# A change to a kernel

A Trainium2 kernel in Tile. Each change is traced through the code before it is run; then its result is given, and at the end why.

## The inputs

From the reference program:

~~~python
D_MODEL = 1024
BATCH = 1
SEQ = 1024
DEPTH = 2
CHUNK = 64
N_META = 16
EPS = 1e-6
GLA_HEADS = 4
GLA_DV = D_MODEL // 2 // GLA_HEADS
GLA_DK = GLA_DV // 2
GLA_LOWRANK = 16
GLA_TAU = 16.0
FOX_DH = 64
FOX_HEADS = D_MODEL // 2 // FOX_DH
Q_BLOCK = 128
FORGET_BIAS_INIT = 4.0
D_FF = 128 * (-(-8 * D_MODEL // (3 * 128)))
CONV_W = 3
GLA_WIDTH = GLA_HEADS * GLA_DV
FOX_WIDTH = FOX_HEADS * FOX_DH
MIX_WIDTH = GLA_WIDTH + FOX_WIDTH
IN_SIZES = (GLA_HEADS * GLA_DK, GLA_HEADS * GLA_DK, GLA_WIDTH, GLA_WIDTH, GLA_LOWRANK,
            FOX_WIDTH, FOX_WIDTH, FOX_WIDTH, FOX_HEADS)
N_IN = sum(IN_SIZES)
kernel_name = "hymba_style_gla_fox_convffn_streaming"
_drawn_inputs = setup_inputs
def setup_inputs(seed: int = 0) -> dict:
    key = jax.random.key(seed)
    ks = jax.random.split(key, 16)
    def nrm(k, shape, scale):
        return jax.random.normal(k, shape, jnp.float32) * scale
    return {
        'x': nrm(ks[0], (BATCH, SEQ, D_MODEL), 1.0),
        'meta_tokens': nrm(ks[1], (N_META, D_MODEL), 1.0),
        'attn_norm': 1.0 + nrm(ks[2], (DEPTH, D_MODEL), 0.02),
        'w_in': nrm(ks[3], (DEPTH, D_MODEL, N_IN), D_MODEL ** -0.5),
        'w_alpha_up': nrm(ks[4], (DEPTH, GLA_LOWRANK, GLA_HEADS * GLA_DK), GLA_LOWRANK ** -0.5),
        'b_alpha': nrm(ks[5], (DEPTH, GLA_HEADS * GLA_DK), 0.1),
        'b_forget': FORGET_BIAS_INIT + nrm(ks[6], (DEPTH, FOX_HEADS), 0.5),
        'gla_norm': 1.0 + nrm(ks[7], (DEPTH, GLA_WIDTH), 0.02),
        'fox_norm': 1.0 + nrm(ks[8], (DEPTH, FOX_WIDTH), 0.02),
        'w_out': nrm(ks[9], (DEPTH, MIX_WIDTH, D_MODEL), MIX_WIDTH ** -0.5),
        'ffn_norm': 1.0 + nrm(ks[10], (DEPTH, D_MODEL), 0.02),
        'w_up': nrm(ks[11], (DEPTH, D_MODEL, 2 * D_FF), D_MODEL ** -0.5),
        'conv_w': nrm(ks[12], (DEPTH, CONV_W, 2 * D_FF), CONV_W ** -0.5),
        'conv_b': nrm(ks[13], (DEPTH, 2 * D_FF), 0.02),
        'w_down': nrm(ks[14], (DEPTH, D_FF, D_MODEL), D_FF ** -0.5),
        'final_norm': 1.0 + nrm(ks[15], (D_MODEL,), 0.02),
    }
def setup_inputs(seed=0):
    import zlib
    import numpy as np
    out = dict(_drawn_inputs(seed))
    spreads = {}
    factors = {'gla_norm': 5.837,
     'fox_norm': 3.224,
     'ffn_norm': 3.241,
     'conv_b': 3.03,
     'final_norm': 2.872}
    for name, (base, spread) in spreads.items():
        noise = np.random.default_rng([zlib.crc32(name.encode()), seed]).standard_normal(out[name].shape)
        drawn = base * np.exp(spread * noise) if base else spread * noise
        out[name] = __import__('jax').numpy.asarray(drawn.astype(out[name].dtype))
    for name, factor in factors.items():
        out[name] = (out[name] * factor).astype(out[name].dtype)
    return out
~~~

## The kernel

This version passes the check below. Parts that the changes do not touch are left out, as marked.

~~~python
from contextlib import ExitStack
import numpy as np
import concourse.bass as bass
import concourse.tile as tile
from concourse import mybir
from concourse._compat import with_exitstack
from concourse.masks import make_identity
F32 = mybir.dt.float32
F32R = mybir.dt.float32r
BF16 = mybir.dt.bfloat16
AF = mybir.ActivationFunctionType
ALU = mybir.AluOpType
AX = mybir.AxisListType
PSUM = bass.MemoryType.PSUM
DRAM = bass.MemoryType.DRAM
D = 1024
SEQ = 1024
DEPTH = 2
META = 16
T = META + SEQ
KD = D // 128
NFF = 22
EPS = 1e-6
BIG = 3.0e38
CH = [(0, 400), (400, 384), (784, 256)]
# ... lines 26 to 28 left out
CTILES = [(0, 4), (4, 7), (7, 9)]
FT, NT, FIRST = 116, 9, 112
CH_FOX = [(0, 344), (344, 348), (692, 348)]
# ... lines 32 to 34 left out
M_GK, M_GQ, M_GV, M_GR, M_REM, M_FQ, M_FK, M_FV, M_WO, M_UP = 0, 2, 4, 8, 12, 13, 17, 21, 25, 33
N_M = M_UP + 2 * NFF
V_AN, V_FN, V_BA, V_CW, V_CB, V_GN, V_XN, V_BF = 0, 8, 16, 18, 150, 194, 198, 202
NV = 203
V_FIN = DEPTH * NV
# ... lines 40 to 42 left out
NSPLIT = 4
class Slots:
# ... lines 45 to 47 left out
    def add(self, pool, n, prefix):
        ids = [(pool, f"{prefix}{i}") for i in range(n)]
        self.free += ids
        return ids
# ... lines 52 to 54 left out
    def get(self, dtype, name, shape=(128, T), first=()):
        id = next((i for i in self.free if i in first), None) or next(i for i in self.free if i not in self.lent)
        self.free.remove(id)
        pool, tag = id
        t = pool.tile(list(shape), dtype, tag=tag, name=name)
        return Slot(t, id)
    def put(self, *slots):
        for s in slots:
            self.free.append(s.id)
# ... lines 64 to 71 left out
    def tile(self, shape, dtype, tag, name):
        pool, bufs = self.tags[tag]
        return pool.tile(shape, dtype, tag=tag, name=name, bufs=bufs)
# ... lines 75 to 80 left out
    def add(self, gen, cost):
        self.q.append(gen)
        self.left += cost
# ... lines 84 to 98 left out
class Kern:
    def __init__(self, ctx, tc, hT0, wm, wd, vec, wau, out):
        self.tc, self.nc, self.ctx = tc, tc.nc, ctx
        self.hT0, self.wm, self.wd, self.wau_d, self.out = hT0, wm, wd, wau, out
        nc = self.nc
        nc.scalar.preload_act_table_set("natural_log_exp_and_others")
        c = ctx.enter_context(tc.tile_pool(name="consts", bufs=1))
# ... lines 106 to 115 left out
        self.wp = ctx.enter_context(tc.tile_pool(name="w", bufs=3))
        self.slots = Slots()
        self.slots.add(ctx.enter_context(tc.tile_pool(name="slots", bufs=1)), NSLOT, "s")
        dp = ctx.enter_context(tc.tile_pool(name="dr", bufs=1, space=DRAM))
# ... lines 120 to 123 left out
        self.actd = [dp.tile([128, T], F32, name=f"actd{j}") for j in range(NFF)]
# ... lines 125 to 127 left out
    def v(self, lyr, off, i=0, rows=slice(None)):
        o = lyr * NV + off + i
        return self.vec[rows, o:o + 1]
    def weights(self, src, slots=None):
        nc = self.nc
        nk = src.shape[1]
# ... lines 134 to 136 left out
        for k0 in range(0, nk, 4):
            n = min(4, nk - k0)
            raw = self.wp.tile([128, 4, 128], F32, tag="raw", name="raw", bufs=4)
            nc.sync.dma_start(raw[:, :n, :], src[:, k0:k0 + n, :])
# ... lines 141 to 145 left out
            nc.scalar.copy(hi[:, :n, :], raw[:, :n, :])
            eng = nc.gpsimd if self.att else nc.vector
            eng.tensor_tensor(out=lo[:, :n, :], in0=raw[:, :n, :], in1=hi[:, :n, :].bitcast(F32), op=ALU.subtract)
# ... lines 149 to 151 left out
    def narrow_weights(self, src):
        nc = self.nc
        parts = []
        for k0 in range(0, src.shape[1], 4):
            raw = self.wp.tile([128, 4, 128], F32, tag="raw", name="raw", bufs=4)
            nc.sync.dma_start(raw[:], src[:, k0:k0 + 4, :])
            both = self.wp.tile([128, 4, 128], F32R, tag="hi", name="both")
            nc.scalar.copy(both[:, :, 0:64], raw[:, :, 0:64])
            nc.vector.tensor_tensor(out=both[:, :, 64:128], in0=raw[:, :, 0:64],
                                    in1=both[:, :, 0:64].bitcast(F32), op=ALU.subtract)
            parts += [both[:, k, :] for k in range(4)]
        return parts
    def stream(self, tiles):
        ahead = None
        for i, (src, f) in enumerate(tiles):
            w = ahead if ahead is not None else self.weights(src)
            ahead = self.weights(tiles[i + 1][0]) if i + 1 < len(tiles) else None
            f(w)
    def mm3(self, ps, w, x, c0, n, first, last, more=False):
# ... lines 171 to 179 left out
    def unit(self, pp, box, src, ks, xs, c0, n, evac, before=None):
        if "w" not in box:
            box["w"] = self.weights(src)
        if before:
            before()
        if not box.get("ahead"):
            box["ahead"] = True
            nxt = box["work"].after(box)
            if nxt is not None and "w" not in nxt:
                nxt["w"] = self.weights(nxt["src"])
        w = box["w"]
        ps = pp.tile([128, 512], F32, tag="mm", name="mm")
# ... lines 192 to 198 left out
    def add_tile(self, work, pp, src, xs, chunks, evac, ks=range(KD), w=None, before=None):
        box = {"src": src, "work": work}
# ... lines 201 to 203 left out
        for j, (c0, n) in enumerate(chunks):
            work.add(self.unit(pp, box, src, ks, xs, c0, n, evac, (before or {}).get(j)), len(ks) * 3 * mm_us(n))
    def dense3(self, pp, w, xs, chunks, evac):
        pss = [pp.tile([128, 512], F32, tag="mm", name="mm") for _ in chunks]
# ... lines 208 to 212 left out
        for (c0, n), ps in zip(chunks, pss):
            evac(ps[:, :n], c0, n)
    def rsqrt(self, out, v, y0, a, pin=False, scale=1.0):
        nc = self.nc
        if pin:
            with self.tc.issue_after(self.preload.ins):
                nc.scalar.activation(y0, v, AF.Ln, scale=scale)
        else:
            nc.scalar.activation(y0, v, AF.Ln, scale=scale)
        nc.scalar.activation(y0, y0, AF.Exp, scale=-0.5)
        nc.vector.scalar_tensor_tensor(out=a, in0=y0, scalar=-0.5 * scale, in1=y0, op0=ALU.mult, op1=ALU.mult)
        nc.vector.tensor_tensor(out=a, in0=a, in1=v, op=ALU.mult)
        nc.vector.scalar_tensor_tensor(out=out, in0=a, scalar=1.5, in1=y0, op0=ALU.add, op1=ALU.mult)
    def norm_begin(self, tp, gain):
        s = self.slots
        return {"x": [(s.get(F32R, f"xh{k}"), s.get(F32R, f"xl{k}")) for k in range(KD)],
                "r": s.get(F32, "r"), "gain": gain, "tp": tp, "done": set(), "fed": set()}
    def norm_feed(self, nm, k, h, c0, n, add=None):
        self.norm_split(nm, k, h, c0, n)
        self.norm_square(nm, h, c0, n, add)
    def norm_split(self, nm, k, h, c0, n):
        nc = self.nc
        if nm["gain"] is not None:
            xh, xl = nm["x"][k]
            nc.scalar.mul(xh[:, c0:c0 + n], h, nm["gain"](k))
            nc.vector.scalar_tensor_tensor(out=xl[:, c0:c0 + n], in0=h, scalar=nm["gain"](k),
                                           in1=xh[:, c0:c0 + n].bitcast(F32), op0=ALU.mult, op1=ALU.subtract)
    def norm_square(self, nm, h, c0, n, add=None):
# ... lines 241 to 243 left out
        acc = nm["r"][:, c0:c0 + n]
        if first:
            nc.scalar.activation(acc, h, AF.Square)
        else:
            sq = nm["tp"].tile([128, 400], F32, tag="sq", name="sq", bufs=2)
            nc.scalar.activation(sq[:, :n], h, AF.Square)
            (add or nc.gpsimd).tensor_tensor(out=acc, in0=acc, in1=sq[:, :n], op=ALU.add)
    def norm_scale(self, nm, pp, c0, n, tag="mm"):
        nc = self.nc
        r = nm["r"][:, c0:c0 + n]
        if c0 not in nm["done"]:
            nm["done"].add(c0)
            ps = pp.tile([128, 512], F32, tag=tag, name="ssq")
# ... lines 257 to 261 left out
            nc.vector.tensor_scalar(out=vv[:, :n], in0=ps[:, :n], scalar1=1.0 / D, scalar2=EPS,
                                    op0=ALU.mult, op1=ALU.add)
            self.rsqrt(r, vv[:, :n], y0[:, :n], a[:, :n], nm.pop("pin", False))
        return r
    def split(self, hi, lo, src, scale=None):
        nc = self.nc
        if scale is None:
            nc.scalar.copy(hi, src)
            nc.vector.tensor_tensor(out=lo, in0=src, in1=hi.bitcast(F32), op=ALU.subtract)
        else:
            nc.scalar.mul(hi, src, scale)
            nc.vector.scalar_tensor_tensor(out=lo, in0=src, scalar=scale, in1=hi.bitcast(F32),
                                           op0=ALU.mult, op1=ALU.subtract)
    def log_sigmoid(self, dst, tmp, x, b, one):
        nc = self.nc
        nc.scalar.activation(tmp, x, AF.Abs, bias=b)
        nc.scalar.activation(tmp, tmp, AF.Exp, scale=-1.0)
        nc.scalar.activation(tmp, tmp, AF.Ln, bias=one)
        nc.vector.tensor_scalar(out=dst, in0=x, scalar1=b, scalar2=0.0, op0=ALU.add, op1=ALU.min)
        nc.vector.tensor_tensor(out=dst, in0=dst, in1=tmp, op=ALU.subtract)
    def head(self, tiles, pp, nm, feed):
        s = self.slots
        held, w, waiting = [], [], []
# ... lines 285 to 289 left out
        for j, (c0, n) in enumerate(CH):
            for t, (src, evac) in enumerate(tiles):
                if j == 0:
                    pair = [s.get(F32R, "wl", (128, KD, 128)) for _ in range(2)] if t else None
                    held += pair or []
                    if t == 0:
                        w.append(feed["w"] if feed else self.narrow_weights(src))
                    else:
                        w.append(self.weights(src, pair))
# ... lines 299 to 328 left out
        s.put(*held)
    def gla_products(self, lyr, p, gp, pp, nm, g):
# ... lines 331 to 333 left out
        g["gk"] = gk = s.get(F32, "gk")
        g["gq"] = gq = s.get(F32, "gq")
        g["gv"] = [s.get(F32, "gv", (128, 8, 128)) for _ in range(2)]
        g["gvm"] = gvm = gp.tile([META, 2, 128], F32, tag="gvm", name="gvm", bufs=2)
        def ev_k(ps, c0, n):
            nc.vector.tensor_tensor(out=gk[:, c0:c0 + n], in0=ps, in1=rs(c0, n), op=ALU.mult)
            if c0 + n == T:
                self.later.append(lambda: self.gla_decay(lyr, p, gp, pp, g))
        def ev_q(ps, c0, n):
            nc.vector.scalar_tensor_tensor(out=gq[:, c0:c0 + n], in0=ps, scalar=0.125, in1=rs(c0, n),
                                           op0=ALU.mult, op1=ALU.mult)
        def ev_v(hh):
            def ev(ps, c0, n):
                vt = gp.tile([128, 400], F32, tag="vt", name="vt", bufs=3)
                nc.vector.tensor_tensor(out=vt[:, :n], in0=ps, in1=rs(c0, n), op=ALU.mult)
                self.later.append(lambda: self.to_natural(pp, vt, c0, n, self.gv_store(g["gv"][hh], gvm, hh)))
            return ev
        W = lambda m: self.wm[lyr, m]
        return [(W(M_GK + p), ev_k), (W(M_GV + 2 * p), ev_v(0)), (W(M_GV + 2 * p + 1), ev_v(1)), (W(M_GQ + p), ev_q)]
    def gv_store(self, gv, gvm, hh):
        nc = self.nc
        def st(t0, nt, src, meta):
            if meta:
                nc.vector.tensor_copy(gvm[:, hh, :], src)
            else:
                nc.scalar.copy(gv[:, t0 - 1:t0 - 1 + nt, :], src)
        return st
    def to_natural(self, pp, src, c0, n, store):
        nc = self.nc
        t0, t1 = CTILES[[c for c, _ in CH].index(c0)]
        tr = pp.tile([128, 4, 128], F32, tag="tr", name="tr")
        off, meta = 0, t0 == 0
        if meta:
            nc.tensor.transpose(tr[0:META, 3, :], src[:, 0:META], self.ident[:])
            off, t0 = META, 1
        for j in range(t1 - t0):
            nc.tensor.transpose(tr[:, j, :], src[:, off + 128 * j:off + 128 * j + 128], self.ident[:])
        store(t0, t1 - t0, tr[:, :t1 - t0, :], False)
        if meta:
            store(0, 1, tr[0:META, 3, :], True)
    def gla_decay(self, lyr, p, gp, pp, g):
        nc = self.nc
        rem, gk = g["rem"], g["gk"]
        A = gp.tile([128, T], F32, tag="A", name="A")
        B = gp.tile([128, T], F32, tag="B", name="B")
        for c0, n in CH:
# ... lines 380 to 382 left out
            self.log_sigmoid(B[:, c0:c0 + n], A[:, c0:c0 + n], z[:, :n], self.v(lyr, V_BA, p),
                             self.ones[:, 0:1])
        nc.vector.tensor_tensor_scan(out=A[:], data0=self.reset[:], data1=B[:], initial=0.0,
                                     op0=ALU.mult, op1=ALU.add)
        Ar = A[:, META:T].rearrange("p (c t) -> p c t", t=64)
        Br = B[:, META:T].rearrange("p (c t) -> p c t", t=64)
        nc.vector.tensor_tensor(out=Br, in0=Ar[:, :, 63:64].to_broadcast([128, 16, 64]), in1=Ar,
                                op=ALU.subtract)
        nc.vector.tensor_tensor(out=B[:, 0:META], in0=A[:, META - 1:META].to_broadcast([128, META]),
                                in1=A[:, 0:META], op=ALU.subtract)
        g["dec"] = dec = gp.tile([128, 16], F32, tag="dec", name="dec", bufs=2)
        nc.scalar.activation(dec[:], Ar[:, :, 63:64].rearrange("p c t -> p (c t)"), AF.Exp, scale=1.0 / 16)
        nc.scalar.activation(B[:], B[:], AF.Exp, scale=1.0 / 16)
        nc.vector.tensor_tensor(out=gk[:, :T], in0=gk[:, :T], in1=B[:], op=ALU.mult)
    def gla_steps(self, lyr, p, gp, pp, g, fill):
# ... lines 398 to 401 left out
        for (c0, n), (t0, t1) in zip([(0, META), (META, 384)] + CH[1:], [(0, 1), (1, 4)] + CTILES[1:]):
            nt = t1 - t0
            rows = META if t0 == 0 else 128
# ... lines 405 to 410 left out
            chunks = [(0, 0, META, None)] if t0 == 0 else \
                [(j, 64 * b, 64 * b + 64, 2 * (t0 - 1 + j) + b) for j in range(nt) for b in range(2)]
# ... lines 413 to 415 left out
            for j, r0, r1, c in chunks:
# ... lines 417 to 420 left out
                for hh in range(2):
                    val = gvm[:, hh, :] if t0 == 0 else gv[hh][r0:r1, t0 - 1 + j, :]
# ... lines 423 to 425 left out
            for u, (j, r0, r1, c) in zip(us, chunks):
# ... lines 427 to 429 left out
                else:
                    nc.vector.scalar_tensor_tensor(out=Sn[:], in0=S[:], scalar=dec[:, c:c + 1],
                                                   in1=u, op0=ALU.mult, op1=ALU.add)
# ... lines 433 to 439 left out
            for hh in range(2):
# ... lines 441 to 445 left out
                nc.vector.tensor_scalar(out=vv[:rows, :nt], in0=vv[:rows, :nt], scalar1=1.0 / 128,
                                        scalar2=EPS, op0=ALU.mult, op1=ALU.add)
# ... lines 448 to 450 left out
                on = gp.tile([128, 3, 128], F32, tag="on", name="on", bufs=2)
                nc.vector.tensor_tensor(out=on[:rows, :nt, :], in0=ps,
                                        in1=y0.unsqueeze(2).to_broadcast([rows, nt, 128]), op=ALU.mult)
                ons.append(on)
            fill(3.0)
            for hh in range(2):
# ... lines 457 to 460 left out
                nc.scalar.mul(og[:, :n], tr[:].rearrange("p a b -> p (a b)")[:, :n],
# ... lines 462 to 464 left out
        self.slots.put(gk, gq, *gv)
    def fox_products(self, lyr, p, work, sp, pp, nm, q):
# ... lines 467 to 470 left out
        q["qA"] = qA = [s.get(F32R, f"qA{e}") for e in range(2)]
        q["kA"] = kA = [s.get(F32R, f"kA{e}") for e in range(2)]
        q["kL"] = kL = [s.get(F32R, f"kL{e}", first=s.lent) for e in range(2)]
        q["V"] = V = [s.get(F32R, f"V{e}", (128, 8, 2, 64)) for e in range(2)]
        q["Vm"] = Vm = self.vmp.tile([FT, 2, 2, 64], F32R, tag="Vm", name="Vm", bufs=2)
        lo, hi = slice(0, 64), slice(64, 128)
        def ev_q(ps, c0, n):
            cs = slice(c0, c0 + n)
            t = sp.tile([128, 400 if self.vt_bufs == 3 else 348], F32, tag="vt", name="qt", bufs=self.vt_bufs)[:, :n]
            nc.vector.scalar_tensor_tensor(out=t, in0=ps, scalar=-0.125, in1=rs(c0, n),
                                           op0=ALU.mult, op1=ALU.mult)
            for e, (own, oth) in enumerate(((lo, hi), (hi, lo))):
                nc.scalar.copy(qA[e][own, cs], t[own])
                nc.gpsimd.tensor_tensor(out=qA[e][oth, cs], in0=t[own], in1=qA[e][own, cs].bitcast(F32),
                                        op=ALU.subtract)
        def ev_k(ps, c0, n):
            cs = slice(c0, c0 + n)
            t = sp.tile([128, 400 if self.vt_bufs == 3 else 348], F32, tag="vt", name="kt", bufs=self.vt_bufs)[:, :n]
            nc.vector.tensor_tensor(out=t, in0=ps, in1=rs(c0, n), op=ALU.mult)
            nc.scalar.copy(kA[0][:, cs], t)
            nc.gpsimd.tensor_tensor(out=kL[0][:, cs], in0=t, in1=kA[0][:, cs].bitcast(F32), op=ALU.subtract)
# ... lines 492 to 495 left out
        def natural(vt, c0, n):
            t0 = 3 * [c for c, _ in CH_FOX].index(c0)
            tr = pp.tile([128, 4, 128], F32, tag="tr", name="tr")
            for j in range(3):
                o = self.start_of(t0 + j) - c0
                nc.tensor.transpose(tr[:FT, j, :], vt[:, o:o + FT], self.ident[:])
            nt = min(3, NT - 1 - t0)
            for e in range(2):
                d = slice(64 * e, 64 * e + 64)
                self.split(V[e][:FT, t0:t0 + nt, 0, :], V[e][:FT, t0:t0 + nt, 1, :], tr[:FT, :nt, d])
                if nt < 3:
                    self.split(Vm[:, e, 0, :], Vm[:, e, 1, :], tr[:FT, 2, d])
        def ev_v(ps, c0, n):
            vt = sp.tile([128, 400 if self.vt_bufs == 3 else 348], F32, tag="vt", name="vt", bufs=self.vt_bufs)
            nc.vector.tensor_tensor(out=vt[:, :n], in0=ps, in1=rs(c0, n), op=ALU.mult)
            self.later.append(lambda: natural(vt, c0, n))
        for m, ev in ((M_FQ + p, ev_q), (M_FK + p, ev_k), (M_FV + p, ev_v)):
            self.add_tile(work, pp, self.wm[lyr, m], xs, CH_FOX, ev)
    def fox_free(self, q):
        self.slots.put(*q["qA"], *q["kA"], *q["kL"], *q["V"])
    def gr_products(self, lyr, h, work, ap, pp, nm, dst=None):
        nc = self.nc
        def ev(ps, c0, n):
# ... lines 519 to 522 left out
            nc.vector.tensor_tensor(out=x, in0=ps, in1=nm["r"][:, c0:c0 + n], op=ALU.mult)
# ... lines 524 to 526 left out
            nc.scalar.activation(e, e, AF.Exp, scale=-1.0)
            nc.scalar.activation(y, e, AF.Ln, bias=self.ones[:, 0:1])
            nc.scalar.activation(y, y, AF.Exp, scale=-1.0)
            nc.vector.tensor_tensor(out=og, in0=x, in1=og, op=ALU.mult)
            nc.vector.scalar_tensor_tensor(out=e, in0=e, scalar=1.0, in1=y, op0=ALU.add, op1=ALU.mult)
            nc.vector.scalar_tensor_tensor(out=y, in0=e, scalar=-2.0, in1=y, op0=ALU.add, op1=ALU.mult)
            to = e if dst is None else dst[:, c0:c0 + n]
            nc.vector.scalar_tensor_tensor(out=to, in0=y, scalar=-1.0, in1=og, op0=ALU.mult, op1=ALU.mult)
            if dst is None:
                nc.gpsimd.dma_start(self.mixd[h][:, c0:c0 + n], e)
        self.add_tile(work, pp, self.wm[lyr, M_GR + h], nm["x"], CH_FOX, ev)
# ... lines 538 to 543 left out
    def fox_scores(self, e, i, q, cb, den, ap, pp):
# ... lines 545 to 550 left out
        for c0, n in SCORES:
# ... lines 552 to 559 left out
            nc.vector.tensor_tensor_reduce(out=S[:rows, :n], in0=S[:rows, :n], in1=cb[:rows, c0:k1],
                                           scale=1.0, scalar=(BIG if ci == 0 else m[:rows, ci - 1:ci]),
# ... lines 562 to 566 left out
        for ci, (S, n) in enumerate(Ss):
# ... lines 568 to 571 left out
            nc.scalar.activation(P[:rows, :n], S[:rows, :n], AF.Exp, scale=-1.0, bias=m[:rows, nch - 1:nch],
# ... lines 573 to 593 left out
    def fox_av(self, e, tiles, q, PT, avs, pp, part):
# ... lines 595 to 610 left out
        if last < 4 * part + 4:
            nc.scalar.copy(avs[:, e, :width], av[:, :width])
    def fox_fold(self, tiles, avs, den, ap, pp):
# ... lines 614 to 623 left out
        nc.scalar.copy(f[:rows, :nt], fo[:rows, :nt, :, 0])
        nc.vector.tensor_tensor(out=f[:rows, :nt], in0=fo[:rows, :nt, :, 1], in1=f[:rows, :nt], op=ALU.add)
        on = sq = ap.tile([128, 2, 2, 64], F32, tag="fon", name="fon", bufs=1)
        nc.scalar.activation(sq[:rows, :nt], f[:rows, :nt], AF.Square)
        vv, d2, y0, a = (ap.tile([128, 2, 2], F32, tag=f"f{x}", name=f"f{x}", bufs=2)[:rows, :nt] for x in "vdya")
        nc.vector.scalar_tensor_tensor(out=d2, in0=den[:rows, :nt], scalar=64.0 * EPS,
                                       in1=den[:rows, :nt], op0=ALU.mult, op1=ALU.mult)
# ... lines 631 to 633 left out
        self.rsqrt(fl(y0), fl(vv), fl(y0), fl(a), scale=1.0 / 64)
        for ti in range(nt):
            nc.vector.tensor_tensor(out=on[:rows, ti], in0=f[:rows, ti],
                                    in1=y0[:, ti, :].unsqueeze(2).to_broadcast([rows, 2, 64]), op=ALU.mult)
        return on
    def fox_store(self, lyr, p, tiles, on, ap, pp, mix):
# ... lines 640 to 652 left out
        nc.scalar.mul(st[:, :n], trf[:, :n], self.v(lyr, V_XN, p))
        nc.gpsimd.dma_start(self.mixd[4 + p][:, c0:c0 + n], st[:, :n])
    def fox(self, lyr, ap, pp, qs, plan, mix3):
# ... lines 656 to 668 left out
        for n in range(len(steps) + 8):
# ... lines 670 to 678 left out
            if n < len(steps):
# ... lines 680 to 683 left out
                if g == 0 and e == 0 and ti == 1:
                    if p:
                        self.slots.put(*cbs[p - 1])
                    cbs[p] = [self.slots.get(F32, "cb") for _ in range(2)]
# ... lines 688 to 710 left out
        self.slots.put(*cbs[3])
# ... lines 712 to 716 left out
    def fox_schedule(self, lyr, at, n, p, e, ti, i, tiles, Ps, st, q, ap, pp, mix3):
        PT = st[e]
        def T_(ci, P):
            def f():
                if ti == len(tiles) - 1 and ci == 0:
                    for key in range(2):
                        PT[key] = ap.tile([FT, 4, 2, 2 * FT], F32R, tag=f"PT{key}", name=f"PT{key}", bufs=1)
# ... lines 724 to 742 left out
            st["on"] = self.fox_fold(tiles, st["avs"], st["den"], ap, pp)
        def store():
            self.fox_store(lyr, p, tiles, st["on"], ap, pp, mix3() if p == 3 else None)
# ... lines 746 to 750 left out
    def attention(self, lyr, nm, hsrc, chunks, feed):
        tc, nc, s = self.tc, self.nc, self.slots
        with tc.tile_pool(name=f"aps{lyr}", bufs=2, space=PSUM, reuse_waits="tile") as pp2, \
                tc.tile_pool(name=f"aps1{lyr}", bufs=1, space=PSUM, reuse_waits="tile") as pp1, \
                tc.tile_pool(name=f"vm{lyr}", bufs=2, reuse_waits="tile") as self.vmp:
            pp = PsumTags({"mm": (pp2, 2), "S": (pp1, 3), "tr": (pp2, 2), "av": (pp1, 1)})
            qs = [{} for _ in range(4)]
            self.vt_bufs = 3
            with tc.tile_pool(name=f"gla{lyr}", bufs=1, reuse_waits="tile") as gp:
                nm["tp"] = gp
                fd = feed(self.wm[lyr, M_REM])
# ... lines 762 to 768 left out
                lc = gp.tile([128, T], F32, tag="A", name="lc")
                lr = slice(32, 40)
                def ev_rem(ps, c0, n):
                    r = self.norm_scale(nm, pp, c0, n)
                    t = gp.tile([40, 400], F32, tag="rt", name="rt", bufs=2)[:, :n]
                    nc.scalar.copy(t, ps[64:104])
                    nc.vector.tensor_tensor(out=t, in0=ps[0:40], in1=t, op=ALU.add)
                    nc.vector.tensor_tensor(out=t, in0=t, in1=r[0:40], op=ALU.mult)
                    nc.scalar.copy(rem[0:16, c0:c0 + n], t[0:16])
                    self.log_sigmoid(rem[lr, c0:c0 + n], lc[lr, c0:c0 + n], t[lr],
                                     self.v(lyr, V_BF, 0, lr), self.ones[lr, 0:1])
                    if c0 + n == T:
                        nc.vector.tensor_tensor_scan(out=lc[lr, :], data0=self.ones[lr, 0:1].to_broadcast([8, T]),
                                                     data1=rem[lr, :], initial=0.0, op0=ALU.mult, op1=ALU.add)
                        nc.gpsimd.dma_start(self.cd[:], lc[lr, :])
                work = Work()
                add = lambda tiles: [self.add_tile(work, pp, src, nm["x"], CH, ev) for src, ev in tiles]
                g = [{"rem": rem}, {"rem": rem}]
                tiles = [(self.wm[lyr, M_REM], ev_rem)] + self.gla_products(lyr, 0, gp, pp, nm, g[0])
# ... lines 788 to 802 left out
            with tc.tile_pool(name=f"att{lyr}", bufs=2, reuse_waits="tile") as ap, \
                    tc.tile_pool(name=f"lent{lyr}", bufs=1, reuse_waits="tile") as lp:
                s.lent = s.add(lp, 2, f"a{lyr}_")
                box = {}
                KORD = (4, 5, 0, 1, 2, 3, 6)
                def plan(p):
# ... lines 809 to 813 left out
                        self.gr_products(lyr, p, w, ap, pp, nm)
                    elif p == 3:
                        land = box["land"] = [s.get(F32, f"h{k}") for k in range(KD - 1)]
                        for k in (4, 5, 0, 1, 2):
                            nc.gpsimd.dma_start(land[k][:, :T], self.mixd[k][:])
                        self.gr_products(lyr, 3, w, ap, pp, nm, land[3])
                    elif p == 4:
                        land = box["land"]
                        for c0, n in reversed(CH):
                            nc.gpsimd.dma_start(land[6][:, c0:c0 + n], self.mixd[6][:, c0:c0 + n])
                        for x in nm["x"]:
                            s.put(*x)
                        s.put(nm["r"])
                        mix = box["mix"] = [(s.get(F32R, f"mh{k}"), s.get(F32R, f"ml{k}")) for k in range(KD)]
                        hT = box["hT"] = land + [s.get(F32, "h7")]
                        ready = self.weights(self.wm[lyr, M_WO])
                        def split(j):
                            c0, n = CH[j]
                            for k in KORD:
                                self.split(mix[k][0][:, c0:c0 + n], mix[k][1][:, c0:c0 + n], land[k][:, c0:c0 + n])
                            for m in range(NSPLIT):
                                nc.gpsimd.dma_start(hT[m][:, c0:c0 + n], hsrc[m][:, c0:c0 + n])
                        split(2)
                        for m in range(NSPLIT):
                            def ev(ps, c0, n, m=m):
                                h = hT[m][:, c0:c0 + n]
                                nc.vector.tensor_tensor(out=h, in0=ps, in1=h, op=ALU.add)
                            first = {} if m else {"w": ready, "before": {0: lambda: split(1), 1: lambda: split(0)}}
                            self.add_tile(w, pp, self.wm[lyr, M_WO + m], mix, chunks[::-1], ev, ks=KORD, **first)
                    return w
                self.fox(lyr, ap, pp, qs, plan, lambda: box["mix"][KD - 1])
            for m in range(NSPLIT, KD):
                nc.sync.dma_start(box["hT"][m][:, chunks[0][0]:T], hsrc[m][:, chunks[0][0]:T])
                s.drop(s.lent)
                s.lent = []
        self.att = False
        return box["mix"], box["hT"]
    def up_operand(self, lyr, j, p, fw, raws, odd):
        nc = self.nc
        if j not in raws:
            u, g = self.wm[lyr, M_UP + 2 * j], self.wm[lyr, M_UP + 2 * j + 1]
            q = raws[j] = {}
            for name, src, k0, own in (("A11", u, 0, True), ("A21", g, 0, False), ("A22", g, 4, False), ("A12", u, 4, True)):
                q[name] = self.wp.tile([128, 4, 128], F32, tag="raw", name="raw", bufs=4) if own else \
                    fw.tile([128, 4, 128], F32, tag="raw2", name="raw2")
                nc.sync.dma_start(q[name][:], src[:, k0:k0 + 4, :])
        q = raws[j]
        def combine(out, a, b, op):
            if out not in q:
                q[out] = fw.tile([128, 4, 128], F32, tag="raw2", name="raw2")
            nc.vector.tensor_tensor(out=q[out][:], in0=q[a][:], in1=q[b][:], op=op)
        if p == 6:
            combine("S1", "A21", "A22", ALU.add)
            combine("S2", "S1", "A11", ALU.subtract)
        elif p == 7:
            combine("A21", "A11", "A21", ALU.subtract)
        elif p == 3:
            combine("A12", "A12", "S2", ALU.subtract)
        src = q[{1: "A11", 2: "A12", 3: "A12", 4: "A22", 5: "S1", 6: "S2", 7: "A21"}[p]]
        pool, x = (fw, "2") if odd else (self.wp, "")
        hi = pool.tile([128, 4, 128], F32R, tag="hi" + x, name="hi", bufs=3)
        lo = pool.tile([128, 4, 128], F32R, tag="lo" + x, name="lo", bufs=3)
        nc.scalar.copy(hi[:], src[:])
        nc.vector.tensor_tensor(out=lo[:], in0=src[:], in1=hi[:].bitcast(F32), op=ALU.subtract)
        return [(hi[:, k, :], lo[:, k, :]) for k in range(4)]
    def ffn_up(self, lyr, mix, hT, pp, fw, halves, o0, during_last):
        nc, s = self.nc, self.slots
        W = halves[2]
# ... lines 882 to 888 stand in the diff
        half_slot = lambda name: s.get(F32, name, (128, 2, 520))
        X = {}
        def operand(x):
            X[x] = [[s.get(F32R, f"x{x}", (128, 2, 520)) for _ in range(2)] for _ in range(2)]
        def put(x, k, src, lo=None):
# ... lines 894 to 934 stand in the diff
                x = hT[m][:, sl[h]]
                nc.vector.tensor_tensor(out=two(x), in0=used(ps), in1=two(x), op=ALU.add)
                nc.gpsimd.dma_start(self.hm[m][:, sl[h]], x)
                if i == 0:
                    nc.scalar.activation(acc[:, sl[h]], x, AF.Square)
                else:
# ... lines 941 to 956 stand in the diff
            s.put(sq, *tmp)
# ... lines 958 to 1000 stand in the diff
            nc.scalar.activation(t[:, o0:T], hb[:, o0:T], AF.Identity, scale=cw(2), bias=self.v(lyr, V_CB, idx))
            for i in (1, 0):
                a = max(o0, 2 - i)
                o = t[:, a:T]
                nc.vector.scalar_tensor_tensor(out=o, in0=hb[:, a - 2 + i:T - 2 + i], scalar=cw(i), in1=o,
                                               op0=ALU.mult, op1=ALU.add)
            s.put(hb)
# ... lines 1008 to 1031 stand in the diff
                if j == NFF - 1:
                    self.preload = self.tc.keep_in_program_order(
                        nc.scalar.preload_act_table_set("natural_log_exp_and_others"))
                nc.vector.tensor_tensor(out=uo, in0=uo, in1=go, op=ALU.mult)
                nc.gpsimd.dma_start(self.actd[j][:, o0:T], uo)
                s.put(u, g)
# ... lines 1038 to 1047 stand in the diff
                before[i]()
# ... lines 1049 to 1055 stand in the diff
                hi_, lo_ = (X[p][e][k // 2].t[:, k % 2, :] for e in range(2))
                for c in range(2):
                    self.mm3(ps[:, c, :n], w[k], (hi_, lo_), c * n, n, first and k == 0, k == 3, not first)
            evacuate(j, p)
            if j == NFF - 1:
                for x in X.pop(p):
                    s.put(*x)
                during_last(p)
    def load_act(self, j, o0, acts):
        nc, s = self.nc, self.slots
        t = s.get(F32, "st")
        nc.sync.dma_start(t[:, o0:T], self.actd[j][:, o0:T])
        ah, al = s.get(F32R, "ah"), s.get(F32R, "al")
        self.split(ah[:, o0:T], al[:, o0:T], t[:, o0:T])
        s.put(t)
        acts[j] = (ah, al)
    def down_tiles(self, lyr, hT, pp, o0, dchunks, acts):
        nc, s = self.nc, self.slots
        def down(i, m):
            g0, ng = FGROUPS[i]
            def f(w):
                def ev(ps, c0, n):
                    h = hT[m][:, c0:c0 + n]
                    nc.vector.tensor_tensor(out=h, in0=ps, in1=h, op=ALU.add)
                self.dense3(pp, w, [acts[j] for j in range(g0, g0 + ng)], dchunks, ev)
                if m == KD - 1:
                    for j in range(g0, g0 + ng):
                        s.put(*acts.pop(j))
                    if i + 2 < len(FGROUPS):
                        a, b = FGROUPS[i + 2]
                        for j in range(a, a + b):
                            self.load_act(j, o0, acts)
            return (self.wd[lyr, m][:, g0:g0 + ng, :], f)
        return [down(i, m) for i in range(len(FGROUPS) - 1) for m in range(KD)]
    def down_last(self, lyr, hT, pp, dchunks, acts, at_end, es):
        nc, s = self.nc, self.slots
        g0, ng = FGROUPS[-1]
        w, held = [], []
        for m in range(KD):
            if m % 2 == 0:
                pair = [s.get(F32R, "wl", (128, 2, 4, 128), es) for _ in range(2)]
# ... lines 1097 to 1100 left out
        for c0, n in dchunks:
            for m in range(KD):
# ... lines 1103 to 1105 left out
                h = hT[m][:, c0:c0 + n]
                nc.vector.tensor_tensor(out=h, in0=ps[:, :n], in1=h, op=ALU.add)
                final = nxt["gain"] is None
# ... lines 1109 to 1111 left out
                elif m == 3 and c0 != dchunks[0][0]:
                    self.norm_scale(nxt, pp, *before)
                    if c0 + n < T:
                        self.final(nxt, hT, pp, *before, pool=4)
            if final and c0 + n == T:
                self.norm_scale(nxt, pp, c0, n)
                self.final(nxt, hT, pp, *before, pool=2)
                self.final(nxt, hT, pp, c0, n)
            before = (c0, n)
        for x in a:
            s.put(*x)
        s.put(*held)
        return nxt
    def final(self, nm, hT, pp, c0, n, pool=3):
        nc = self.nc
        r = self.norm_scale(nm, pp, c0, n)
        gain = lambda k: self.vec[:, V_FIN + k:V_FIN + k + 1]
        on_pool = [k % pool == pool - 1 for k in range(KD)]
        for k in range(KD):
            if on_pool[k]:
                nc.scalar.mul(hT[k][:, c0:c0 + n], hT[k][:, c0:c0 + n], gain(k))
        for k in range(KD):
            t = self.slots.get(F32, "ot")
            h = hT[k][:, c0:c0 + n]
            if on_pool[k]:
                nc.gpsimd.tensor_tensor(out=t[:, :n], in0=h, in1=r, op=ALU.mult)
            else:
                nc.vector.scalar_tensor_tensor(out=t[:, :n], in0=h, scalar=gain(k), in1=r, op0=ALU.mult, op1=ALU.mult)
            (nc.scalar if k % 2 else nc.sync).dma_start(self.out[k, :, c0 - META:c0 - META + n], t[:, :n])
            self.slots.put(t)
    def run(self):
        tc, nc, s = self.tc, self.nc, self.slots
        nm = self.norm_begin(None, lambda k: self.v(0, V_AN, k))
        def feed(src):
            land = [s.get(F32, "hin") for _ in range(KD)]
            part = lambda j, k: (land[k][:, CH[j][0]:sum(CH[j])], *CH[j])
            def load(j):
                c0, n = CH[j]
                for k in range(KD):
                    nc.sync.dma_start(land[k][:, c0:c0 + n], self.hT0[k, :, c0:c0 + n])
            w = self.narrow_weights(src)
            return {"w": w, "load": load,
                    "split": lambda j: [self.norm_split(nm, k, *part(j, k)) for k in range(KD)],
                    "square": lambda j: [self.norm_square(nm, *part(j, k)) for k in range(KD)],
                    "end": lambda: s.put(*land)}
        hsrc = [self.hT0[k] for k in range(KD)]
        for lyr in range(DEPTH):
            last = lyr == DEPTH - 1
            chunks = CH_LAST if last else CH
            mix, hT = self.attention(lyr, nm, hsrc, chunks, feed)
            o0 = CH_OUT[0][0] if last else 0
            dch = CH_OUT if last else CH
            acts, early = {}, {1: 2, 6: 2, 2: 1, 7: 2, 5: 1, 4: 1, 3: 1}
            def during_last(p):
                for _ in range(early[p]):
                    self.load_act(len(acts), o0, acts)
# ... lines 1168 to 1174 stand in the diff
                        tc.tile_pool(name=f"down{lyr}", bufs=1, reuse_waits="tile") as dp:
                    ids += s.add(dp, 4, f"d{lyr}_")
                    hT = [s.get(F32, f"h{k}", first=ids) for k in range(KD)]
                    for k in range(KD):
                        nc.sync.dma_start(hT[k][:, o0:T], self.hm[k][:, o0:T])
                    def at_end():
                        s.drop([i for i in s.free if i in ids])
                        if not last:
                            n = self.norm_begin(dp, lambda k: self.v(lyr + 1, V_AN, k))
                        else:
                            n = {"r": s.get(F32, "r"), "gain": None, "tp": dp, "done": set(), "fed": set()}
                        n["pin"] = True
                        return n
                    self.stream(self.down_tiles(lyr, hT, pp, o0, CH_DOWN if last else CH, acts))
                    nm = self.down_last(lyr, hT, pp, dch, acts, at_end, ids)
                    s.put(*hT)
                    s.drop([i for i in s.free if i in ids])
            hsrc = self.hd
            feed = lambda src: None
@with_exitstack
def kernel_body(ctx: ExitStack, tc: tile.TileContext, hT0, wm, wd, vec, wau, out):
    Kern(ctx, tc, hT0, wm, wd, vec, wau, out).run()
def layout(x, meta_tokens, attn_norm, w_in, w_alpha_up, b_alpha, b_forget, gla_norm, fox_norm, w_out,
           ffn_norm, w_up, conv_w, conv_b, w_down, final_norm):
    hT0 = np.concatenate([meta_tokens, x[0]], axis=0).T.reshape(KD, 128, T)
    gq, gk, gv, gr, glr, fq, fk, fv, ff = np.split(w_in, np.cumsum([256, 256, 512, 512, 16, 512, 512, 512]), axis=2)
    zero = lambda n: np.zeros((DEPTH, D, n), w_in.dtype)
    rem = np.concatenate([glr, zero(16), ff, zero(88)], axis=2)
    up = w_up.reshape(DEPTH, D, 2, NFF, 128).transpose(0, 1, 3, 2, 4).reshape(DEPTH, D, 2 * NFF * 128)
    cols = np.concatenate([gk, gq, gv, gr, rem, fq, fk, fv, w_out, up], axis=2)
    wm = cols.reshape(DEPTH, KD, 128, N_M, 128).transpose(0, 3, 2, 1, 4)
    wd = w_down.reshape(DEPTH, NFF, 128, KD, 128).transpose(0, 3, 2, 1, 4)
    vec = np.zeros((128, V_FIN + 8), w_in.dtype)
    for l in range(DEPTH):
        b = l * NV
        for off, a in ((V_AN, attn_norm[l]), (V_FN, ffn_norm[l]), (V_BA, b_alpha[l]),
                       (V_CW, conv_w[l].reshape(-1)), (V_CB, conv_b[l]), (V_GN, gla_norm[l]),
# ... lines 1212 to 1217 left out
    return {"hT0": hT0, "wm": wm, "wd": wd, "vec": vec, "wau": wau}
# ... lines 1219 to 1237 left out
~~~

## The check

Each version is built for the chip and then run in the instruction-level simulator with its race detector on. The run must end, and the outputs must be finite and agree with the reference within bounds. A version can fail by a data race, a semaphore race, a deadlock, NaN or inf, wrong values, a read of memory that it has not written, or a refusal by the build. The simulator fills memory that was never written with NaN and refuses most reads of bytes that still belong to an earlier tile. Tile gives a tile its slot at its first write; tiles of one tag take their slots in the order in which the code first writes them, while other ready work may be reordered; a deadlock over slots is found when the kernel is built.

## Change 1, to the kernel above

~~~diff
--- before.py
+++ after.py
@@ -882,7 +882,7 @@
         n = W // 2
         sl = [slice(c, c + W) for c in halves[:2]]
         gain = lambda k: self.v(lyr, V_FN, k)
-        bank2 = lambda name, tag: pp.tile([128, 2, 512], F32, tag=tag, name=name, bufs=2)
+        bank2 = lambda name, i: pp.tile([128, 2, 512], F32, tag=f"p{i}", name=name, bufs=1)
         used = lambda ps: ps[:, :, :n]
         two = lambda ap: ap.rearrange("p (a b) -> p a b", b=n)
         half = lambda slot, i: slot.t[:, i, :W]
@@ -894,41 +894,46 @@
             hi_, lo_ = (X[x][i][k // 2].t[:, k % 2, :W] for i in range(2))
             nc.scalar.copy(hi_, src)
             (lo or nc.vector).tensor_tensor(out=lo_, in0=src, in1=hi_.bitcast(F32), op=ALU.subtract)
-        seq = [(j, p) for p in (1, 2, 6, 7, 5, 4, 3) for j in range(2)]
-        seq += [(2, 1)]
-        for j in range(2, NFF - 1):
+        seq = [(j, p) for j in range(3) for p in (1, 2)] + [(j, p) for p in (6, 7) for j in range(3)]
+        seq += [(2, 4), (0, 4), (1, 4), (0, 5), (1, 5), (0, 3), (1, 3), (2, 5), (3, 1), (2, 3)]
+        for j in range(3, NFF - 1):
             seq += [(j, 2), (j, 6), (j, 5), (j, 7), (j + 1, 1), (j, 4), (j, 3)]
         seq += [(NFF - 1, p) for p in (6, 5, 7, 2, 4, 3)]
+        def place(j, p):
+            if p == 1:
+                return 3 if j == 2 else j % 2
+            if p == 2:
+                return 2 if j < 3 else 3
+            return 3 if j == 1 else 2
         raws, ops = {}, []
         def ensure(i):
             while len(ops) < min(i + AHEAD + 1, len(seq)):
                 ops.append(self.up_operand(lyr, *seq[len(ops)], fw, raws, len(ops) % 2))
         acc, sq = s.get(F32, "r"), half_slot("sq")
         tmp = [half_slot("nt") for _ in range(2)]
-        order = sorted(range(KD), key=lambda m: (m % NSPLIT, -m))
+        gt, dd = half_slot("gt"), [half_slot("dd") for _ in range(2)]
+        orders = [(4, 0, 5, 1, 6, 2, 7, 3), (0, 4, 1, 5, 2, 6, 3, 7)]
+        diff = lambda k: half(dd[k // 2], k % 2)
         def scale(h):
-            ps, r = bank2("ssq", "x"), acc[:, sl[h]]
+            ps, r = bank2("ssq", 3), acc[:, sl[h]]
             for c in range(2):
                 nc.tensor.matmul(ps[:, c, :n], self.ones[:], acc[:, halves[h] + c * n:halves[h] + c * n + n],
                                  start=True, stop=True)
             vv, y0, a = half(tmp[0], 0), half(tmp[0], 1), half(tmp[1], 0)
             nc.vector.tensor_scalar(out=two(vv), in0=used(ps), scalar1=1.0 / D, scalar2=EPS, op0=ALU.mult, op1=ALU.add)
             self.rsqrt(r, vv, y0, a)
-        def first_half():
-            scale(0)
-            for x in (1, 2):
-                operand(x)
-            for k in range(KD):
-                h = hT[k][:, sl[0]]
-                nc.vector.scalar_tensor_tensor(out=h, in0=h, scalar=gain(k), in1=acc[:, sl[0]], op0=ALU.mult, op1=ALU.mult)
-                put(1 + k // 4, k % 4, h)
+        def first_operand(k):
+            h = hT[k][:, sl[0]]
+            nc.vector.scalar_tensor_tensor(out=h, in0=h, scalar=gain(k), in1=acc[:, sl[0]], op0=ALU.mult, op1=ALU.mult)
+            put(1 + k // 4, k % 4, h)
+        turn = {1: (), 3: (0, 1), 4: (2,), 5: (3, 4), 6: (5,), 7: (6, 7)}
         def wout(i, h):
-            m = order[i]
+            m = orders[h][i]
             k0 = KD - 1 if m < NSPLIT else 0
             def f(w):
                 if h == 1 and i == KD - 1:
                     ensure(0)
-                ps = bank2("wo", "ax"[i % 2])
+                ps = bank2("wo", i % 4)
                 for k in range(len(w)):
                     for c in range(2):
                         self.mm3(ps[:, c, :n], w[k], mix[k0 + k], halves[h] + c * n, n, k == 0, k == len(w) - 1)
@@ -941,16 +946,24 @@
                     t = half(sq, i % 2)
                     nc.scalar.activation(t, x, AF.Square)
                     (nc.vector if h and i > 5 else nc.gpsimd).tensor_tensor(out=acc[:, sl[h]], in0=acc[:, sl[h]], in1=t, op=ALU.add)
-                if h == 1 and m < NSPLIT:
-                    nc.scalar.mul(x, x, gain(m))
-                    nc.vector.scalar_tensor_tensor(out=x, in0=hT[m + 4][:, sl[1]], scalar=gain(m + 4), in1=x,
+                if h == 0:
+                    return
+                if m < NSPLIT:
+                    nc.scalar.mul(half(gt, m % 2), x, gain(m))
+                else:
+                    nc.vector.scalar_tensor_tensor(out=diff(m - 4), in0=x, scalar=gain(m), in1=half(gt, m % 2),
                                                    op0=ALU.mult, op1=ALU.subtract)
-                if h == 1 and i == 1:
-                    first_half()
+                if i == 1:
+                    scale(0)
+                    operand(1)
+                    operand(2)
+                for k in turn.get(i, ()):
+                    first_operand(k)
             return (self.wm[lyr, M_WO + m][:, k0:KD, :], f)
         self.stream([wout(i, h) for h in range(2) for i in range(KD)])
         for x in mix:
             s.put(*x)
+        s.put(gt)
         lowk, highk, t0, t1 = hT[:4], hT[4:], sl[0], sl[1]
         def second_half():
             scale(1)
@@ -958,43 +971,35 @@
         def make_t23():
             operand(6)
             for k in range(4):
-                x, y = lowk[k][:, t1], lowk[k][:, t0]
+                x, y = diff(k), lowk[k][:, t0]
                 nc.vector.tensor_tensor(out=x, in0=x, in1=acc[:, t1], op=ALU.mult)
                 nc.vector.tensor_tensor(out=y, in0=x, in1=y, op=ALU.add)
                 put(6, k, y)
             operand(7)
             for k in range(4):
-                put(7, k, lowk[k][:, t1])
+                put(7, k, diff(k))
+            s.put(*dd)
+        def make_n4():
+            operand(4)
+            for k in range(4):
+                x = highk[k][:, t0]
+                nc.gpsimd.tensor_tensor(out=x, in0=x, in1=lowk[k][:, t0], op=ALU.subtract)
+                put(4, k, x)
         def make_t1():
             operand(5)
             for k in range(4):
-                x, y = highk[k][:, t1], lowk[k][:, t1]
+                x, y = highk[k][:, t1], lowk[k][:, t0]
                 nc.vector.scalar_tensor_tensor(out=x, in0=x, scalar=gain(4 + k), in1=acc[:, t1], op0=ALU.mult, op1=ALU.mult)
-                nc.gpsimd.tensor_tensor(out=y, in0=x, in1=lowk[k][:, t0], op=ALU.subtract)
+                nc.gpsimd.tensor_tensor(out=y, in0=x, in1=y, op=ALU.subtract)
                 put(5, k, y)
-            s.put(acc)
-        def make_n4():
-            for k in range(4):
-                x = highk[k][:, t0]
-                nc.gpsimd.tensor_tensor(out=x, in0=x, in1=lowk[k][:, t0], op=ALU.subtract)
-            s.put(*lowk)
-            operand(4)
-            for k in range(4):
-                put(4, k, highk[k][:, t0])
+            s.put(acc, *lowk)
         def make_b22():
             operand(3)
             for k in range(4):
                 put(3, k, highk[k][:, t1])
             s.put(*highk)
-        before = {2: second_half, 4: make_t23, 8: make_t1, 10: make_n4, 12: make_b22}
+        before = {1: second_half, 2: make_t23, 7: make_n4, 9: make_t1, 12: make_b22}
         st = {}
-        shared = {}
-        def third(j):
-            if j > 1:
-                return half_slot("u3"), 0
-            if not shared:
-                shared["s"] = half_slot("u3")
-            return shared["s"], j
         def conv(hb, idx):
             t = s.get(F32, "cv")
             cw = lambda i: self.v(lyr, V_CW, 44 * i + idx)
@@ -1008,24 +1013,22 @@
             return t
         def evacuate(j, p):
             q = st[j]
-            add = lambda out, ps, t: nc.vector.tensor_tensor(out=two(out), in0=used(ps), in1=two(t), op=ALU.add)
+            add = lambda out, ps: nc.vector.tensor_tensor(out=two(out), in0=used(ps), in1=two(out), op=ALU.add)
             copy = lambda out: nc.scalar.copy(two(out), used(q["a"]))
             if p == 1:
-                q["A"] = half_slot("u12")
-                copy(half(q["A"], 0))
+                q["u"] = s.get(F32, "hu")
+                copy(q["u"][:, t0])
             elif p == 6:
-                copy(half(q["A"], 1))
+                copy(q["u"][:, t1])
             elif p == 7:
-                q["B"], q["i"] = third(j)
-                copy(half(q["B"], q["i"]))
+                q["g"] = s.get(F32, "hg")
+                copy(q["g"][:, t1])
             elif p == 4:
                 copy(q["g"][:, t0])
             elif p == 2:
-                q["u"] = s.get(F32, "hu")
-                add(q["u"][:, t0], q["y"], half(q["A"], 0))
+                add(q["u"][:, t0], q["y"])
             elif p == 3:
-                add(q["u"][:, t1], q["x"], half(q["A"], 1))
-                s.put(q["A"])
+                add(q["u"][:, t1], q["x"])
                 u, g = conv(q["u"], j), conv(q["g"], j + NFF)
                 uo, go = u[:, o0:T], g[:, o0:T]
                 nc.scalar.activation(go, go, AF.Silu)
@@ -1038,10 +1041,7 @@
                 del st[j]
             q.setdefault("done", set()).add(p)
             if p in (5, 7) and {5, 7} <= q["done"]:
-                q["g"] = s.get(F32, "hg")
-                add(q["g"][:, t1], q["x"], half(q["B"], q["i"]))
-                if j:
-                    s.put(q["B"])
+                add(q["g"][:, t1], q["x"])
         for i, (j, p) in enumerate(seq):
             ensure(i)
             if i in before:
@@ -1049,7 +1049,7 @@
             q = st.setdefault(j, {})
             bank, first = {2: "y", 5: "x", 3: "x"}.get(p, "a"), p in (1, 2, 5)
             if first:
-                q[bank] = bank2("up", "a" if p == 1 else "x")
+                q[bank] = bank2("up", place(j, p))
             ps, w = q[bank], ops[i]
             ops[i] = None
             for k in range(4):
@@ -1168,7 +1168,7 @@
             with tc.tile_pool(name=f"ffn{lyr}", bufs=1, reuse_waits="tile") as fp, \
                     tc.manual_schedule(engines={mybir.EngineType.PE}):
                 ids = s.add(fp, 6, f"e{lyr}_")
-                with tc.tile_pool(name=f"ups{lyr}", bufs=2, space=PSUM, reuse_waits="tile") as pp, \
+                with tc.tile_pool(name=f"ups{lyr}", bufs=1, space=PSUM, reuse_waits="tile") as pp, \
                         tc.tile_pool(name=f"up{lyr}", bufs=7, reuse_waits="tile") as fw:
                     self.ffn_up(lyr, mix, hT, pp, fw, HALVES_LAST if last else HALVES, o0, during_last)
                 with tc.tile_pool(name=f"dps{lyr}", bufs=8, space=PSUM, reuse_waits="tile") as pp, \
~~~

### Trace

1. The hunks in order.
 - `bank2` now takes an index: tags `p0` to `p3`, `bufs=1`, shape [128,2,512] F32.
 - `seq` opens with three `j` in flight instead of two. `place` maps each opening product to a tag.
 - New half slots `gt` and two `dd` appear, with `orders` replacing `order`.
 - `scale` uses tag `p3`. `first_half` is broken into `first_operand(k)`, spread over `turn`.
 - `wout` uses `i % 4` and writes differences into `dd` through `gt`.
 - `make_t23`, `make_n4`, `make_t1` and `before` are re-ordered; T1 now overwrites `lowk[k][:, t0]`.
 - `evacuate` drops `u12` and `u3` and writes straight into `hu` and `hg`.
 - The `ups` pool goes to `bufs=1`. `up_operand` and the pool `up` with `bufs=7` are unchanged.

2. PSUM size. One tile is 2*512*4 = 4096 bytes, two banks. Four tags with one buffer each are 8 banks, which is all of the 16 KiB. Each `c` starts in its own bank, so the two groups of a tile do not clear each other's bits. This closes.

3. PSUM reuse. Could an opening product take a tag whose holder still has to accumulate?
 - (0,1) takes p0, (1,1) p1, (2,1) p3. The three `p == 2` products take p2 in turn, each evacuated by one add.
 - (2,4) at index 12 ends p3; (1,5) at index 16 takes it. (0,5) takes p2 at 15, ends with (0,3) at 17; (2,5) takes it at 19.
 - (3,1) takes p1 at 20, after (1,4) at 14.
 - Middle trip j=10: (10,2) p3, (10,5) p2, (11,1) p1, while (10,a) sits in p0. Last: (21,a) is p1, (21,5) p2, (21,2) p3.
 No tag is needed early.

4. Are the differences right? With `orders[1]`, i=0 gives `gt` half 0 = gain(0)*h0, and i=1 (m=4) writes `diff(0)` = gain(4)*h4 - half 0. For m=3, i=6 writes half 1, and m=7 reads half 1. The high rows at t1 stay unscaled until `make_t1` scales them. `turn` covers k = 0 to 7 once, all after `scale(0)` and both `operand` calls at i=1. This closes.

5. Does T1 over `lowk` t0 lose T2? `make_t23` at 2 writes T2 there and puts it as operand 6. `make_n4` at 7 reads T2 and writes the high t0. `make_t1` at 9 computes `x - y` in place, and `put(5, k, y)` reads it. N4 is first in code, and Tile keeps that order. Operands 6, 7, 4, 5 and 3 are first used at 6, 9, 12, 15 and 17, each after its maker at 2, 2, 7, 9 and 12.

6. Evacuation. `q["u"]` comes at `p == 1` and `q["g"]` at `p == 7`; every later use follows. t0 of u gets P1+P2, t1 of u gets P1+P6 then P5+P3, g t1 gets P1+P6+P7+P5, g t0 gets the `a` chain. The add on {5,7} is traced before the `p == 3` matmuls add to the same bank. For j=0 it is traced at 15, with (0,3) at 17. The sums are right.

7. Operand tiles of the weights, first trips. `q[name] = self.wp.tile(... tag="raw", ... bufs=4) if own` takes A11 and A12, two per `j`. `fw.tile(... tag="raw2")` takes A21, A22, S1 and S2, with 7 slots. Ops 0 to 5 are (0,1), (0,2), (1,1), (1,2), (2,1), (2,2). Op 6 is (0,6), op 9 is (0,7).
 - `raw`: A11(0), A12(0), A11(1), A12(1) fill all four. A11(2) at op 4 is the fifth, A12(2) the sixth.
 - `raw2` in code order: A21(0), A22(0), A21(1), A22(1), A21(2), A22(2), S1(0) fill all seven. S2(0) is the eighth.

8. What can release a `raw` slot for A11(2)? A11(0) is read by op 0, by `combine("S2", "S1", "A11", ...)` at op 6, and by `combine("A21", "A11", "A21", ...)` at op 9. Ready work may be reordered, so the last two could in principle run before op 4. A12(0) is read last at op 17 (`combine("A12", "A12", "S2", ...)` also needs S2(0)). A11(1) needs S2(1), a still later `raw2` tile; A12(1) waits likewise for op 18. So A11(2) needs S2(0) in every case.

9. What can release a `raw2` slot for S2(0)?
 - A21(0): its last readers are the `hi` copy and `lo` subtract of op 9. Op 9 is odd, hence tag `hi2`, and `hi2` tiles are first written in the order of ops 1, 3, 5, 7, 9. Op 5 is (2,2), whose source is A12(2). That tile needs a `raw` slot.
 - A22(0): read at op 13, again `hi2`, behind op 5.
 - A21(1), A22(1): the S1(1) combine needs a `raw2` tile behind S2(0).
 - A21(2), A22(2): S1(2) is later still.
 - S1(0): read by the S2(0) combine itself and at op 15.
 None can go before S2(0).

10. The ring is therefore: A11(2) and A12(2) wait for A11(0), which waits for the S2(0) combine, which waits for A21(0), which waits for op 9's `hi2`, which is behind op 5's `hi2`, which waits for A12(2). If the sync DMAs of A21(2) and A22(2) are stuck behind A11(2), S1(0) cannot be first written either, and the ring only shortens.

11. Did the old sequence escape it? There only j=0 and 1 were live: four `raw` tiles fit. The eighth `raw2` was S2(1) at op 5; A21(0) was released by op 6, tag `hi`, behind ops 0, 2 and 4, none waiting for S2(1). With j=2 first at op 14, `raw` slots had readers that could finish. So the count agrees with the passing code, and the third `j` makes the difference. `AHEAD` is not printed, but it sets only tracing distance; it changes neither tag order nor the accessors.

12. Forecast: PSUM placement, the arithmetic and the operands hold. The slot ring over `raw`, `raw2` and `hi2` exists on every schedule and should be found while the kernel is built, before any access runs.

Verdict before the run: it deadlocks (chance of passing: 4 in 100).

### Result

The version deadlocked.

~~~text
DeadlockException: Deadlock detected!
Tile h0_13086 (needed by I-13094, InstDMACopy from kernel.py::1179) is waiting for a slot of tag 'e0_2' of pool 'ffn0' (bufs=1); all of that tag's slots are held by x2_7528.
Tile h2_13088 (needed by I-13096, InstDMACopy from kernel.py::1179) is waiting for a slot of tag 'e0_4' of pool 'ffn0' (bufs=1); all of that tag's slots are held by x2_7530.
Tile raw_7774 (needed by I-7775, InstDMACopy from kernel.py::859) is waiting for a slot of tag 'raw' (without tag= or offset=, a tile's tag is its name) of pool 'w' (bufs=4); all of that tag's slots are held by raw_7742, raw_7748, raw_7758, raw_7764.
Tile h1_13087 (needed by I-13095, InstDMACopy from kernel.py::1179) is waiting for a slot of tag 'e0_3' of pool 'ffn0' (bufs=1); all of that tag's slots are held by x2_7529.
Tile h3_13089 (needed by I-13097, InstDMACopy from kernel.py::1179) is waiting for a slot of tag 'e0_5' of pool 'ffn0' (bufs=1); all of that tag's slots are held by x2_7531.
Tile raw2_7914 (needed by I-7915, InstTensorTensor from kernel.py::864) is waiting for a slot of tag 'raw2' (without tag= or offset=, a tile's tag is its name) of pool 'up0' (bufs=7); all of that tag's slots are held by raw2_7744, raw2_7746, raw2_7760, raw2_7762, raw2_7776, raw2_7778, raw2_7912.
If the tiles on a line above must be live at the same time, raise bufs= for their tag or give some of them another tag.
  line 1233, in kernel: with _tile.TileContext(nc) as tc:
~~~

## Trying a fix

Steps 7 to 10 found it: `raw_7774` is A11(2), waiting behind the four `raw` tiles of j=0 and 1; `raw2_7914` is S2(0), waiting while S1(0), `raw2_7912`, fills the seventh slot. The `h0_13086` to `h3_13088` lines only follow. The three-`j` `seq` needs shorter weight lifetimes.

~~~diff
--- before.py
+++ after.py
@@ -851,8 +851,14 @@
     def up_operand(self, lyr, j, p, fw, raws, odd):
         nc = self.nc
-        if j not in raws:
+        every = ("A11", "A21", "A22", "A12")
+        early = j < 3
+        if early or j not in raws:
+            need = {1: ("A11",), 2: ("A12",), 3: every, 4: ("A22",), 5: ("A21", "A22"),
+                    6: ("A11", "A21", "A22"), 7: ("A11", "A21")}[p] if early else every
             u, g = self.wm[lyr, M_UP + 2 * j], self.wm[lyr, M_UP + 2 * j + 1]
             q = raws[j] = {}
             for name, src, k0, own in (("A11", u, 0, True), ("A21", g, 0, False), ("A22", g, 4, False), ("A12", u, 4, True)):
+                if name not in need:
+                    continue
                 q[name] = self.wp.tile([128, 4, 128], F32, tag="raw", name="raw", bufs=4) if own else \
                     fw.tile([128, 4, 128], F32, tag="raw2", name="raw2")
@@ -863,8 +869,9 @@
                 q[out] = fw.tile([128, 4, 128], F32, tag="raw2", name="raw2")
             nc.vector.tensor_tensor(out=q[out][:], in0=q[a][:], in1=q[b][:], op=op)
-        if p == 6:
+        if p == 6 or (early and p in (3, 5)):
             combine("S1", "A21", "A22", ALU.add)
+        if p == 6 or (early and p == 3):
             combine("S2", "S1", "A11", ALU.subtract)
-        elif p == 7:
+        if p == 7:
             combine("A21", "A11", "A21", ALU.subtract)
         elif p == 3:
~~~

Each operand of j below 3 loads its own tiles and ends their use, so it needs at most two `raw` and four `raw2` slots. At (2,3), beside j=3, the counts are four and six, within 4 and 7. Later trips keep their counts, and no pool grows. The sums keep their order of rounding. The risk is a fault in slots or values that the deadlock hid, or a wait in an unprinted line; both look less likely than a pass. Chance of passing: 82 in 100.

The patched version passed the check.

The pass confirms that the ring is gone with `seq` and `place` kept whole; the patched version was not run on a chip. The text before the patch gives one name wrongly: the last of the four `h` tiles in the message is `h3_13089`, and the number 13088 belongs to `h2`. The patch cures the fault by ending each early operand's use of its tiles. It gives up sharing: for each `j` below 3 it makes 14 block loads instead of 4, forms `S1` three times and `S2` twice. No run tested whether fewer reloads would do.

## Why change 1 failed

The rule comes from the message: a tile waits while all slots of its tag are held, so a ring arises when each holder's last reader needs a tile that is itself waiting. Before the change, only two `j` were open until op 14; their four `raw` tiles fitted, and the readers that free slots could finish without any tile of j=2.

On a chip. The build stops while the instructions are being ordered, so no program exists and nothing reaches a chip.

The trace in hindsight. The forecast was right, and by the true cause; steps 7 to 10 decided it. Step 10 left open whether the loads of `A21(2)` and `A22(2)` would be stuck behind `A11(2)`; the message lists `raw2_7776` and `raw2_7778` as holders, so they had their slots. `AHEAD` was not printed, and step 11 did not rest on its value. The failing build ran none of the PSUM placement and arithmetic of steps 3 to 6. The patched version keeps both, and its pass bears them out for the check.

To carry over. When a reordered loop opens one more item before earlier items finish, count the live tiles of every tag in code order, and follow each holder's last reader through the other tags it needs, here from `raw2` through `hi2` back to `raw`.
